# A change to a kernel

A Trainium2 kernel in raw Bass. Each change is traced through the code before it is run; then its result is given, and at the end why.

## The inputs

From the reference program:

~~~python
D_MODEL = 1024
BATCH = 1
SEQ = 1024
DEPTH = 2
DEC_BATCH = 1
DEC_SEQ = 512
PAST_LEN = 128
GRID_W = 64
NA_HEADS = 8
NA_HEAD_DIM = 64
NA_WIN_ROWS = 8
NA_WIN_COLS = 16
NA_W = NA_HEADS * NA_HEAD_DIM
CONV_CH = 512
CONV_WIDTH = 31
MLA_HEADS = 8
MLA_NOPE = 64
MLA_ROPE = 32
MLA_V = 64
Q_LORA = 256
KV_LORA = 128
ROPE_THETA = 10000.0
ATTN_BLOCK = 128
MLA_W = MLA_HEADS * MLA_V
FNET_GROUPS = 4
FNET_GROUP_DIM = 128
FNET_W = FNET_GROUPS * FNET_GROUP_DIM
PLE_DIM = 256
EPS = 1e-6
N_EVEN = (DEPTH + 1) // 2
N_ODD = DEPTH // 2
EVEN_SPLITS = (NA_W, NA_W, NA_W, NA_W, CONV_CH, CONV_CH, CONV_CH)
ODD_SPLITS = (Q_LORA, KV_LORA, MLA_ROPE, MLA_W, FNET_W, FNET_W)
EVEN_IN = sum(EVEN_SPLITS)
ODD_IN = sum(ODD_SPLITS)
kernel_name = "hybrid_natten_conformer_mla_fnet_encoder"
_drawn_inputs = setup_inputs
def setup_inputs(seed: int = 0) -> dict:
    key = jax.random.key(seed)
    ks = jax.random.split(key, 24)
    f32 = jnp.float32
    def nrm(k, shape, fan_in):
        return jax.random.normal(k, shape, f32) * (fan_in ** -0.5)
    def gain(k, shape):
        return 1.0 + 0.02 * jax.random.normal(k, shape, f32)
    return {
        "x_prompt": jax.random.normal(ks[0], (BATCH, SEQ, D_MODEL), f32),
        "x_sample": jax.random.normal(ks[1], (DEC_BATCH, DEC_SEQ, D_MODEL), f32),
        "p_prompt": jax.random.normal(ks[2], (DEPTH, BATCH, SEQ, PLE_DIM), f32),
        "p_sample": jax.random.normal(ks[3], (DEPTH, DEC_BATCH, DEC_SEQ, PLE_DIM), f32),
        "g_pre": gain(ks[4], (DEPTH, D_MODEL)),
        "g_post": gain(ks[5], (DEPTH, D_MODEL)),
        "w_ple": nrm(ks[6], (DEPTH, PLE_DIM, D_MODEL), PLE_DIM),
        "w_ple_gate": nrm(ks[7], (DEPTH, D_MODEL, D_MODEL), D_MODEL),
        "w_in_e": nrm(ks[8], (N_EVEN, D_MODEL, EVEN_IN), D_MODEL),
        "rpb": 0.1 * jax.random.normal(ks[9], (N_EVEN, NA_HEADS, 2 * NA_WIN_ROWS - 1, 2 * NA_WIN_COLS - 1), f32),
        "dw_w": nrm(ks[10], (N_EVEN, CONV_WIDTH, CONV_CH), CONV_WIDTH),
        "dw_b": 0.02 * jax.random.normal(ks[11], (N_EVEN, CONV_CH), f32),
        "cln_g": gain(ks[12], (N_EVEN, CONV_CH)),
        "cln_b": 0.02 * jax.random.normal(ks[13], (N_EVEN, CONV_CH), f32),
        "w_out_e": nrm(ks[14], (N_EVEN, NA_W + CONV_CH, D_MODEL), NA_W + CONV_CH),
        "w_in_o": nrm(ks[15], (N_ODD, D_MODEL, ODD_IN), D_MODEL),
        "q_norm_g": gain(ks[16], (N_ODD, Q_LORA)),
        "kv_norm_g": gain(ks[17], (N_ODD, KV_LORA)),
        "w_uq": nrm(ks[18], (N_ODD, Q_LORA, MLA_HEADS * (MLA_NOPE + MLA_ROPE)), Q_LORA),
        "w_ukv": nrm(ks[19], (N_ODD, KV_LORA, MLA_HEADS * (MLA_NOPE + MLA_V)), KV_LORA),
        "w_out_o": nrm(ks[20], (N_ODD, MLA_W + FNET_W, D_MODEL), MLA_W + FNET_W),
    }
def setup_inputs(seed=0):
    import zlib
    import numpy as np
    out = dict(_drawn_inputs(seed))
    spreads = {}
    factors = {'g_post': 2.951,
     'rpb': 3.265,
     'cln_g': 3.467,
     'cln_b': 3.714,
     'q_norm_g': 8.0,
     'kv_norm_g': 8.0}
    for name, (base, spread) in spreads.items():
        noise = np.random.default_rng([zlib.crc32(name.encode()), seed]).standard_normal(out[name].shape)
        drawn = base * np.exp(spread * noise) if base else spread * noise
        out[name] = __import__('jax').numpy.asarray(drawn.astype(out[name].dtype))
    for name, factor in factors.items():
        out[name] = (out[name] * factor).astype(out[name].dtype)
    return out
~~~

## The kernel

This version passes the check below. Parts that the changes do not touch are left out, as marked.

~~~python
import math
from contextlib import ExitStack
import concourse.bass as bass
from concourse import mybir
import numpy as np
F32 = mybir.dt.float32
F32R = mybir.dt.float32r
ALU = mybir.AluOpType
ACT = mybir.ActivationFunctionType
AX = mybir.AxisListType
P = 128
D = 1024
# ... lines 13 to 17 left out
HALF = 512
# ... lines 19 to 21 left out
PLE = 256
# ... lines 23 to 27 left out
PAIRCOLS = KC * HALF
QCOLS = PAIRCOLS // 4
# ... lines 30 to 37 left out
THREE = ((0, 0), (0, 1), (1, 0))
class Ctx:
# ... lines 40 to 54 left out
    def sem(self, name):
        s = self.nc.alloc_semaphore(name=name)
        self.sems.append(s)
        return s
    def dram(self):
# ... lines 60 to 69 left out
        self.x2 = d("x2", TOK, D)
# ... lines 71 to 74 left out
        self.qs = d("mla_q", HEADS, P, TOK)
        self.kn = d("mla_kn", HEADS, DH, TOK)
# ... lines 77 to 88 stand in the diff
PLE_AT = 214720
SUMS_AT = 229056
class Region:
    def __init__(self, nc, start):
        self.nc, self.at = nc, start
    def sb(self, name, shape, dt=F32):
        off = -(-self.at // 32) * 32
        self.at = off + 4 * math.prod(shape[1:])
        return self.nc.alloc_sbuf_tensor_at(name, list(shape), dt, offset=off)
def tiles_of(ap, t):
    return ap[t * P:(t + 1) * P, :]
def load_quarter(g, sp, n):
    pair = max(i for i in range(len(PAIRS)) if QBASE[i] <= n)
    off = (n - QBASE[pair]) * QCOLS
    if n >= 2:
        sp.wait_ge(g.w_ready, n - 1)
    src = odd_quarter(g, n) if PAIRS[pair][:2] == "o7" else g.wall[WALL.index(PAIRS[pair]), :, off:off + QCOLS]
    sp.dma_start(g.raw[:, n % 2, :], src).then_inc(g.raw_loaded[n % 2], 16)
def split_quarter(g, pool, n):
    pair = max(i for i in range(len(PAIRS)) if QBASE[i] <= n)
    off = (n - QBASE[pair]) * QCOLS
    hi = g.W[0][:, pair % 2, off:off + QCOLS]
    lo = g.W[1][:, pair % 2, off:off + QCOLS]
    raw = g.raw[:, n % 2, :]
    pool.wait_ge(g.raw_loaded[n % 2], 16 * (n // 2 + 1))
    pool.tensor_tensor(hi, raw, g.zero[:, 0:1].broadcast_to([P, QCOLS]), ALU.add).then_inc(g.w_hi, 1)
    pool.wait_ge(g.w_hi, n + 1)
    pool.tensor_tensor(lo, raw, hi.bitcast(F32), ALU.subtract).then_inc(g.w_ready, 1)
def high_quarter(g, act, n):
    pair = max(i for i in range(len(PAIRS)) if QBASE[i] <= n)
    off = (n - QBASE[pair]) * QCOLS
    act.wait_ge(g.raw_loaded[n % 2], 16 * (n // 2 + 1))
    act.copy(g.W[0][:, pair % 2, off:off + QCOLS], g.raw[:, n % 2, :]).then_inc(g.w_hi, 1)
def low_quarter(g, pool, n):
    pair = max(i for i in range(len(PAIRS)) if QBASE[i] <= n)
    off = (n - QBASE[pair]) * QCOLS
    pool.wait_ge(g.w_hi, n + 1)
    pool.tensor_tensor(g.W[1][:, pair % 2, off:off + QCOLS], g.raw[:, n % 2, :],
                       g.W[0][:, pair % 2, off:off + QCOLS].bitcast(F32), ALU.subtract).then_inc(g.w_ready, 1)
# ... lines 128 to 137 left out
def rms_scale(pool, g, ss, n, done, base):
    w = ss.shape[-1]
    pool.tensor_scalar(ss, ss, 1.0 / n, EPS, ALU.mult, ALU.add).then_inc(done, 1)
# ... lines 141 to 146 left out
def project(g, pe, name, fm, order, psum, unit0, free, done, banks=8, width=HALF, step=None):
    for j in range(12):
# ... lines 149 to 151 left out
        for k in range(KC):
# ... lines 153 to 155 left out
            for a, m in THREE:
                if fm:
                    c, b = order[j]
                    mm = pe.matmul(psum[:, u % banks], w_at(g, name, a, k * HALF + c * P, P),
                                   g.XT[m][:, k, b * 512:(b + 1) * 512], start=i == 0, stop=i == 3 * KC - 1)
                else:
                    mm = pe.matmul(psum[:, u % banks, 0:width], g.XT[a][:, k, j * P:(j + 1) * P],
# ... lines 163 to 168 left out
def in_even(g, na, os):
    nc = g.nc
    names = ["u0", "u1", "q", "v", "k", "ga", "gb"]
    sb = g.region(g.after_rows).sb
    stage = sb("ie_stage", [P, 4, HALF])
    stage_hi = sb("ie_stage_hi", [P, 4, HALF], F32R)
    th = sb("ie_tanh", [P, 2, HALF])
# ... lines 176 to 182 left out
    yb = [stage_hi[:, 2].bitcast(F32), stage_hi[:, 3].bitcast(F32), sb("ie_y", [P, HALF])[:]]
    gpre, ss = sb("ie_gpre", [P, KC]), sb("ie_ss", [P, NT])
    first_x = g.region(g.after_rows).sb("ie_x", [P, 4, D])
    x_at = lambda t: first_x[:, t] if t < 4 else g.W_flat[t // 4 - 1][:, 1, t % 4 * D:(t % 4 + 1) * D]
# ... lines 187 to 193 stand in the diff
    for v in range(KC, 3 * KC):
        GROUP_AT.setdefault((2 + (v - KC) // 4, 1 + (v - KC) // 2 % 2 * KC // 2), []).append(v)
# ... lines 196 to 200 left out
    banks = st.enter_context(nc.psum_tensor("ie_ps", [P, 8, HALF], F32))
    ps, ps_n = banks[:, 0:6], banks[:, 6:8]
    ps_c = [banks[:, 5:7].rearrange("p a c -> p (a c)"), banks[:, 7]]
# ... lines 204 to 207 left out
    stored = [g.sem(f"ie_stored{i}") for i in range(4)]
# ... lines 209 to 224 left out
    for kd in kinds:
        by_act.append(by_act[-1] + (kd in ("tanh_u", "copy", "v")))
        by_dve.append(by_dve[-1] + (kd not in ("tanh_u", "v")))
        slot.append(sum(x in ("copy", "gate") for x in kinds[:len(slot)]) if kd in ("copy", "gate") else None)
# ... lines 229 to 235 stand in the diff
    cc, s, rest = 0, 0, 0
    for u, kd in enumerate(kinds):
        for _ in range(3 if kd in ("tanh_u", "v") else 2):
# ... lines 239 to 251 left out
    g.in_even_stored = [(stored[i], lo_out(i, U)) for i in range(4)]
# ... lines 253 to 278 left out
    def _(sp):
# ... lines 280 to 283 left out
        def load_conv(t):
            if t >= 2:
                sp.wait_ge(conv_t, t - 1)
            sp.dma_start(cin[:, t % 2].rearrange("p (c t) -> p c t", c=4),
# ... lines 288 to 293 stand in the diff
                sp.dma_start(g.ident[:], g.c_ident).then_inc(ident_in, 16)
                sp.dma_start(gpre[:], g.g_pre_cols).then_inc(gpre_in, 16)
        for n in range(4):
            sp.dma_start(first_raw(n), g.wall[0, :, n * QCOLS:(n + 1) * QCOLS]).then_inc(w_in[n], 16)
# ... lines 298 to 303 stand in the diff
            for q in range(4):
                if i + 1 < PIDX["out0_a"] and ((0, 2, 4, 6) if i == 0 else (0, 0, 2, 3))[q] == j:
                    os.wait_stored(sp, sum(x < u for x in SUM_LOADS))
# ... lines 307 to 314 left out
            if kd in ("copy", "gate"):
# ... lines 316 to 319 left out
                sp.dma_start(dest(u, 1), stage[:, slot[u] % 4]).then_inc(stored[slot[u] % 4], 16)
# ... lines 321 to 329 left out
            if u == Y0 - 4:
                sp.wait_ge(conv_stored, 16 * 8)
                for i in range(4):
                    sp.wait_ge(hi_stored[i], hi_out(i, U))
                    sp.wait_ge(stored[i], lo_out(i, 60))
# ... lines 335 to 341 left out
    first = lambda part, n: w_at(g, names[0], part, n * QCOLS, QCOLS)
    @g.cur.gpsimd
    def _(pool):
        def mix(j):
# ... lines 346 to 349 left out
            pool.tensor_tensor(at, at, yb[j % 3], ALU.mult).then_inc(mixed, 1)
# ... lines 351 to 359 left out
        for i in range(2):
            pool.sem_inc(g.raw_loaded[i], 32)
# ... lines 362 to 364 left out
        for n in range(4):
            pool.wait_ge(g.w_hi, n + 1)
            pool.tensor_tensor(first(1, n), first_raw(n), first(0, n).bitcast(F32), ALU.subtract).then_inc(g.w_ready, 1)
# ... lines 368 to 387 left out
    def _(act):
# ... lines 389 to 406 left out
        act.activation(x_at(3), x_at(3), ACT.Copy, scale=ss[:, 3:4]).then_inc(last_scaled, 1)
# ... lines 408 to 413 left out
        for u, kd in enumerate(kinds):
# ... lines 415 to 428 left out
                for j in range(2):
                    na.exponents(act, j)
# ... lines 431 to 436 stand in the diff
                w.then_inc(tanhed if kd == "gate" else ev_act, 1)
                if Y0 <= u < Y0 + NT:
# ... lines 439 to 442 left out
                    act.activation(thy, yb[t % 3], ACT.Tanh, scale=2.0).then_inc(y_tanhed, 1)
# ... lines 444 to 451 left out
    def _(dve):
        def scale_rows(b):
            for t in range(4 * b, 4 * b + (4 if b else 3)):
                dve.wait_ge(scaling, 2 * (b + 2) if b else 2 * (t // 2 + 1))
                dve.tensor_scalar(x_at(t), x_at(t), ss[:, t:t + 1], None, ALU.mult).then_inc(scaled, 1)
        def rows_low(v):
            k, b = GROUPS[v]
# ... lines 459 to 466 stand in the diff
        scale_rows(1)
        dve.wait_ge(g.w_ready, 4)
        for p0, p1 in PADS:
            dve.memset(ubuf[:, :, p0:p1], 0.0).then_inc(padded, 1)
        def u_unit(u):
# ... lines 472 to 477 left out
            dve.scalar_tensor_tensor(ubuf[:, cc, UOFF[b]:UOFF[b] + 512], th[:, i % 2], 1.0, ps[:, u % UB],
                                     ALU.add, ALU.mult).then_inc(ev_dve, 1)
        def gate_unit(u):
# ... lines 481 to 483 left out
            if s >= 4:
                dve.wait_ge(stored[s % 4], 16 * (s // 4))
            dve.scalar_tensor_tensor(stage[:, s % 4], th[:, i % 2], 1.0, ps[:, u % UB],
                                     ALU.add, ALU.mult).then_inc(ev_dve, 1)
        def conv_step(cc, s):
# ... lines 489 to 494 left out
            for i in range(2):
# ... lines 496 to 498 left out
                if s == 0:
                    dve.tensor_scalar(out, ubuf[:, cc, at], wconv[:, cc, 0:1], None, ALU.mult).then_inc(taps, 1)
                elif s < TAPS:
                    dve.scalar_tensor_tensor(out, ubuf[:, cc, at.start + s:at.stop + s], wconv[:, cc, s:s + 1], out,
                                             ALU.mult, ALU.add).then_inc(taps, 1)
                else:
                    dve.tensor_scalar(ubuf[:, cc, at], out, 0.5, wconv[:, cc, TAPS:TAPS + 1], ALU.mult, ALU.add).then_inc(taps, 1)
        def low_unit(u):
            sl, n = slot[u] % 4, names[u // 12]
            dve.wait_ge(ev_act, by_act[u + 1])
            if slot[u] >= 4:
                dve.wait_ge(stored[sl], 16 * (slot[u] // 4))
# ... lines 511 to 513 left out
            for at in parts:
                low = dve.scalar_tensor_tensor(dst[at], src[at], SCALE[n], high[at], ALU.mult, ALU.subtract)
            low.then_inc(ev_dve, 1)
        def finish(t):
            y = yb[t % 3]
            dve.wait_ge(y_tanhed, t + 1)
            dve.scalar_tensor_tensor(y, thy, 1.0, y, ALU.add, ALU.mult).then_inc(urow, 1)
        def normalised(t):
            y = yb[t % 3]
            dve.wait_ge(conv_t, t + 1)
            dve.bn_stats(bn[:, t % 2], ps_n[:, t % 2]).then_inc(stats, 1)
# ... lines 525 to 530 stand in the diff
            if t:
                finish(t - 1)
            dve.wait_ge(pooled, 2 * (t + 1))
            if t >= 3:
                dve.wait_ge(mixed, t - 2)
            dve.tensor_scalar(y, ps_n[:, t % 2], mv[:, t % 2, 0:1], mv[:, t % 2, 1:2], ALU.subtract, ALU.mult).then_inc(yrow, 1)
            dve.wait_ge(yrow, 3 * t + 1)
            dve.tensor_tensor(y, y, cln[:, 0], ALU.mult).then_inc(yrow, 1)
            dve.wait_ge(yrow, 3 * t + 2)
            dve.tensor_tensor(y, y, cln[:, 1], ALU.add).then_inc(yrow, 1)
        for u, kd in enumerate(kinds):
# ... lines 542 to 554 left out
            elif kd == "gate":
                if u == U - 1:
                    for j in range(na.FIRST):
                        na.minimum(dve, banks[:, j % 2], j)
# ... lines 559 to 564 left out
    def _(pe):
# ... lines 566 to 572 left out
        def turn_group(v, tiles=range(4)):
            k, b = GROUPS[v]
            pe.wait_ge(scaled, 4 * b + min(tiles[-1] + 1, 3))
            if tiles[-1] == 3:
                pe.wait_ge(last_scaled, 1)
# ... lines 578 to 588 left out
        def before(pe, u):
            if Y0 <= u < Y0 + NT:
                conv_rows(u - Y0)
            if u == U - 1:
# ... lines 593 to 602 stand in the diff
                turn_group(v, tiles)
        for i, n in enumerate(names):
# ... lines 605 to 607 left out
        na.products(pe, banks[:, 0], 2)
    st.close()
NG = NT // 2
class Pipeline:
# ... lines 612 to 618 left out
    def give(self, eng, *names):
        for n in names:
            if self.CREDIT[n]:
                eng.sem_inc(self[n], self.CREDIT[n])
# ... lines 623 to 634 left out
def attention_tail(g, pl, ps_pv, ps_back, pv_sb, sums, rinv, fold, fold_in):
# ... lines 636 to 648 left out
    def dve_norm(dve, h6, q, dst):
        pl.wait(dve, "back", h6 + q + 1)
        pl.wait(dve, "inverted", h6 + q + 1)
        dve.tensor_tensor(dst, ps_back[:, 0:P].rearrange("p (a d) -> p a d", a=2),
                          rinv[:, q % 2].rearrange("p (a o) -> p a o", o=1).broadcast_to([P, 2, DH]),
                          ALU.mult).then_inc(pl["normed"], 1)
# ... lines 655 to 676 left out
        sem = lambda n: g.sem("na_" + n)
# ... lines 678 to 733 left out
def natten(g, even, rows, os):
    nc = g.nc
    with ExitStack() as st:
        region = g.region(g.base)
        sb = lambda name, shape, dt=F32: region.sb("na_" + name, shape, dt)
# ... lines 739 to 755 left out
        sem = lambda n: g.sem("na_" + n)
# ... lines 757 to 771 left out
        def _(sp):
# ... lines 773 to 797 left out
            for h in range(HEADS):
# ... lines 799 to 808 left out
                if h == HEADS - 2:
                    os.wait_stored(sp, os.EARLY)
# ... lines 811 to 819 left out
        def _(pool):
# ... lines 821 to 827 left out
            def split_v(h):
# ... lines 829 to 838 left out
                for i, (b0, b1) in enumerate(((4, 6), (0, 4))):
# ... lines 840 to 843 left out
                    pool.tensor_tensor(part[:, :, :, DH:P], rows(raw)[:, :, b0:b1], part[:, :, :, 0:DH].bitcast(F32),
                                       ALU.subtract).then_inc(vsplit, 1)
# ... lines 846 to 986 left out
        region = g.region(OP_ROWS)
        self.inb = region.sb(f"op{l}_in", [P, 2, 4, HALF])
        self.end = region.at
        before = len(g.sems)
        sem = lambda n: g.sem(f"op{l}_{n}")
# ... lines 992 to 1028 left out
class Ple:
# ... lines 1030 to 1032 left out
        at = g.region(g.after_rows).sb
        self.p = [at(pre + "p_hi", [P, 2, PLE], F32R), at(pre + "p_lo", [P, 2, PLE], F32R)]
        at = g.region(OP_ROWS + 28672).sb
        second = [at(pre + "w_ple_hi1", [P, 2 * HALF], F32R), at(pre + "w_ple_lo1", [P, 2 * HALF], F32R)]
        at = g.region(PLE_AT).sb
# ... lines 1038 to 1041 left out
        sem = lambda n: g.sem(pre + n)
        self.w_in, self.w_split = sem("pw_in"), sem("pw_split")
        self.p_in, self.p_split, self.mm = [sem("pp_in0"), sem("pp_in1")], sem("pp_split"), sem("ple_mm")
# ... lines 1045 to 1058 left out
    def split_rows(self, pool, u):
# ... lines 1060 to 1063 left out
        pool.tensor_tensor(hi, self.p_raw[:, u % 2], self.g.zero[:, 0:1].broadcast_to([P, PLE]), ALU.add).then_inc(self.p_split, 1)
        pool.wait_ge(self.p_split, 2 * u + 1)
        pool.tensor_tensor(lo, self.p_raw[:, u % 2], hi.bitcast(F32), ALU.subtract).then_inc(self.p_split, 1)
# ... lines 1067 to 1069 left out
def out_proj(g, l, rows, ple):
# ... lines 1071 to 1073 left out
    with ExitStack() as st:
        inb, rows_in, side_in, hi, lo = rows.inb, rows.rows_in, rows.side_in, rows.hi, rows.lo
        mix = g.region(rows.end).sb(pre + "mix", [P, 2, HALF])
        region = g.region(rows.end + 8 * D)
        sb = lambda name, shape, dt=F32: region.sb(pre + name, shape, dt)
# ... lines 1079 to 1083 left out
        sem = lambda n: g.sem(pre + n)
# ... lines 1085 to 1089 left out
        stored, x_in, x1_stored = [[sem(f"{n}{i}") for i in range(2)] for n in ("stored", "x_in", "x1_stored")]
# ... lines 1091 to 1093 left out
        def split(kind, t):
# ... lines 1095 to 1115 left out
        def _(sp):
# ... lines 1117 to 1123 left out
            def load_side(t):
                if t >= 8 or l == 0:
                    if l == 0:
                        sp.wait_ge(turned, turn("side", t - 4))
                    else:
                        sp.wait_ge(lo, split("side", t - 4))
# ... lines 1130 to 1132 left out
            for i in range(NT + lag):
# ... lines 1134 to 1146 left out
                if t >= 0:
                    sp.wait_ge(staged, t + 1)
                    sp.dma_start(tiles_of(g.o, t), ost[:, t % 2]).then_inc(stored[t % 2], 16)
# ... lines 1150 to 1152 left out
            def load_x(t):
                s = t % 2
                if t < 2:
                    sp.wait_ge(mixed, NT)
                    sp.wait_ge(stored[s], 16 * NT // 2)
# ... lines 1158 to 1173 left out
        def _(pool):
            def mix_a(t):
# ... lines 1176 to 1179 left out
                pool.tensor_tensor(mix[:, s], inb[:, s, 0], inb[:, s, 1], ALU.mult).then_inc(mixed, 1)
# ... lines 1181 to 1187 left out
            ple.split_rows(pool, 1)
# ... lines 1189 to 1198 left out
        def _(act):
# ... lines 1200 to 1208 left out
            def evict(t):
                src = product_at(t)
                act.wait_ge(mm_done, t + 1)
                if t >= 2:
                    act.wait_ge(stored[t % 2], 16 * (t // 2))
# ... lines 1214 to 1225 left out
            for i in range(2):
                act.wait_ge(stored[i], 16 * NT // 2)
# ... lines 1228 to 1235 left out
        def _(dve):
            def half_lo(kind, t):
# ... lines 1238 to 1240 left out
                dve.wait_ge(hi, split(kind, t))
                dve.tensor_tensor(at(1), src.rearrange("p (k c) -> p k c", c=P), at(0).bitcast(F32), ALU.subtract).then_inc(lo, 1)
            def split_lo(t):
                at = lambda part: g.XT[part][:, :, t * P:(t + 1) * P]
                dve.wait_ge(hi, 2 * NT + t + 1)
                dve.tensor_tensor(at(1), full_at(t).rearrange("p (k c) -> p k c", c=P), at(0).bitcast(F32), ALU.subtract).then_inc(lo, 1)
# ... lines 1247 to 1250 left out
            for step in range(NT + 2):
                if step < NT:
# ... lines 1253 to 1260 left out
                    dve.scalar_tensor_tensor(x1[:, HALF:D], product_at(NT + t), r, gpost[:, HALF:D], ALU.mult, ALU.mult).then_inc(x1_rows, 1)
                    dve.scalar_tensor_tensor(x1[:, 0:HALF], orl[:, s], r, gpost[:, 0:HALF], ALU.mult, ALU.mult).then_inc(x1_rows, 1)
# ... lines 1263 to 1267 left out
        def _(pe):
            def products(c, t, ks, last):
                name = f"out{l}_" + "ab"[c]
                for k in ks:
                    if t == 0 and k % 2 == 0:
                        pe.wait_ge(g.w_ready, QBASE[PIDX[name]] + k // 2 + 1)
                    for a, m in THREE:
# ... lines 1275 to 1278 left out
            def turn_side(t):
# ... lines 1280 to 1282 left out
                if t >= 2:
                    pe.wait_ge(lo, split("side", t - 2))
                rows_turned(pe, rows.side(t), half_at("side", t), g.ident[:], 4).then_inc(turned, 1)
            def side_half(t):
                pe.wait_ge(lo, split("side", t))
# ... lines 1288 to 1293 left out
            def turn_main(t):
                pe.wait_ge(mixed, t + 1)
                if t >= 2:
                    pe.wait_ge(lo, split("main", t - 2))
# ... lines 1298 to 1302 left out
            for t in range(NT):
                if t + 1 < NT:
                    turn_main(t + 1)
                pe.wait_ge(lo, split("main", t))
# ... lines 1307 to 1321 left out
def gate(g, l, ple, od, os, spent):
    nc = g.nc
    pre = f"gt{l}_"
    dst = g.x2 if l == 0 else g.y
    with ExitStack() as st:
        region = g.region(OP_ROWS)
        sb = lambda name, shape, dt=F32: region.sb(pre + name, shape, dt)
        x1 = sb("x1", [P, 3, HALF])
        th = sb("tanh", [P, 2, HALF])
        x2 = sb("x2", [P, 3, HALF])
# ... lines 1332 to 1335 left out
        ps_p = st.enter_context(nc.psum_tensor(pre + "ps_p", [P, 2, HALF], F32))
        ps = st.enter_context(nc.psum_tensor(pre + "ps", [P, 2, HALF], F32))
        ps_t = st.enter_context(nc.psum_tensor(pre + "ps_t", [P, 2, D], F32))
        sem = lambda n: g.sem(pre + n)
        rows_in, gpre_in, x2a_in = [sem(f"rows_in{i}") for i in range(3)], sem("gpre_in"), [sem("x2a_in0"), sem("x2a_in1")]
# ... lines 1341 to 1346 stand in the diff
        g.gate_banks = [(tanhed, U - 1), (x2_rows, 2 * (U - 2) + 1), (tanhed, U), (x2_rows, 2 * (U - 1) + 1)]
        def copy_h(act, t):
# ... lines 1349 to 1357 left out
        def _(sp):
# ... lines 1359 to 1363 left out
            def load(u):
                c, t, s = u // NT, u % NT, u % 3
                if u >= 3:
# ... lines 1367 to 1372 stand in the diff
                sp.wait_ge(stored[t % 3], 16 * (t // 3 + 1))
                if t >= 2:
                    sp.wait_ge(turned, t - 1)
                sp.dma_start(h[:, t % 2, 0:HALF], tiles_of(g.x2, t)[:, 0:HALF]).then_inc(x2a_in[t % 2], 16)
            for u in range(2):
                load(u)
            for u in range(U):
# ... lines 1380 to 1383 left out
                if u == 6:
                    ple.load_weights(sp, 1)
                if u in (9, 13):
                    os.store(sp, os.EARLY + (u - 9) // 4)
                if u in (6, 10):
                    os.load(sp, os.EARLY + (u - 6) // 4, QBASE[PIDX["o7_0"]])
# ... lines 1390 to 1393 left out
                sp.wait_ge(x2_rows, 2 * (u + 1))
                c, t = u // NT, u % NT
                sp.dma_start(tiles_of(dst, t)[:, c * HALF:(c + 1) * HALF], x2[:, u % 3]).then_inc(stored[u % 3], 16)
                if l == 0 and c == 1:
                    load_x2a(t)
            for i in range(3):
                sp.wait_ge(stored[i], 16 * U // 3)
        @g.cur.gpsimd
        def _(pool):
# ... lines 1403 to 1409 left out
            for u in range(2, U):
                ple.split_rows(pool, u)
                if u == 6:
                    pool.wait_ge(ple.mm, 1)
                    pool.wait_ge(tanhed, 1)
                    pool.wait_ge(x2_rows, 1)
                    pool.wait_ge(stored[0], 16)
                    nc.clear_and_free_semaphores(spent)
                if u == 8:
                    ple.split_weights(pool, 1)
                if u in (2, 3, 4, 5):
                    split_quarter(g, pool, second.pop(0))
                if u in (9, 13):
                    os.first_sums(pool, os.EARLY + (u - 9) // 4)
                    os.second_sums(pool, os.EARLY + (u - 9) // 4)
# ... lines 1425 to 1433 left out
        def _(act):
            for done in g.x1_out:
                act.wait_ge(*done)
            for u in range(U + 3):
                if u == 1:
                    g.split_x1(act, NT - 1)
                if u < U:
# ... lines 1441 to 1443 left out
                    elif u >= 2:
                        act.wait_ge(x2_rows, 2 * (u - 2) + 1)
                    act.activation(th[:, u % 2], ps[:, u % 2], ACT.Tanh, scale=0.5).then_inc(tanhed, 1)
                if l == 0 and 1 <= u <= U:
                    v = u - 1
                    act.wait_ge(x2_rows, 2 * (v + 1))
                    act.activation(th[:, v % 2], x2[:, v % 3], ACT.Square, accum_out=ss[:, v // NT, v % NT:v % NT + 1]).then_inc(squared, 1)
# ... lines 1451 to 1453 left out
                if 0 <= u - U + 4 < FIRST_ENTRIES:
                    e = u - U + 4
                    if e == 0:
                        act.wait_ge(ple.mm, NT)
                        act.wait_ge(ple.w_split, 4)
# ... lines 1459 to 1461 left out
        def _(dve):
            def h_row(t):
# ... lines 1464 to 1470 left out
                dve.scalar_tensor_tensor(h[:, t % 2, 0:HALF], h[:, t % 2, 0:HALF], r, gpre[:, 0:HALF], ALU.mult, ALU.mult).then_inc(h_rows, 1)
                dve.scalar_tensor_tensor(h[:, t % 2, HALF:D], x2[:, u % 3], r, gpre[:, HALF:D], ALU.mult, ALU.mult).then_inc(h_rows, 1)
            for u in range(U + 3):
# ... lines 1474 to 1486 stand in the diff
                    h_row(u - NT - 1)
                if 0 <= u - U + 3 < FIRST_ENTRIES:
                    od.low(dve, u - U + 3)
        @g.cur.tensor
        def _(pe):
            def gate_products(u):
# ... lines 1493 to 1501 left out
                for k in range(KC):
                    wait_quarter(g, pe, name, t, k)
                    for a, m in THREE:
# ... lines 1505 to 1508 left out
            def embedding(u):
                c = u // NT
                if u == 0:
# ... lines 1512 to 1517 stand in the diff
                    for a, m in THREE:
                        mm = pe.matmul(ps_p[:, u % 2], ple.p[a][:, u % 2, k * P:(k + 1) * P], ple.w[c][m][:, k * HALF:(k + 1) * HALF],
                                       start=k + a + m == 0, stop=k == PLE // P - 1 and a == 1)
                mm.then_inc(ple.mm, 1)
# ... lines 1522 to 1555 left out
class OddRows:
    def __init__(self, g):
        self.g = g
        at = lambda off, name, *shape, dt=F32: g.region(g.base + off).sb("io_" + name, [P, *shape], dt)
        self.rows = at(0, "rows", KC, TOK)
        self.u = at(49152, "u", 4 * HTOK)
        self.stage, self.th = at(61440, "stage", 4, HALF), at(69632, "tanh", 2, HALF)
# ... lines 1563 to 1569 left out
        sem = lambda n: g.nc.alloc_semaphore(name="io_" + n)
        self.hi, self.lo, self.mm = sem("hi"), sem("lo"), sem("mm")
# ... lines 1572 to 1593 left out
    def low(self, dve, e):
        dve.wait_ge(self.hi, e + 1)
        dve.tensor_tensor(self.part(1, e), self.source(e), self.part(0, e).bitcast(F32), ALU.subtract).then_inc(self.lo, 1)
def odd_quarter(g, n):
# ... lines 1598 to 1600 left out
    if name[0] == "B":
        k, c = int(name[1]) - 1, int(name[2]) - 1
        return g.wall[WALL.index(ODD_PAIRS[group][c]), :, (2 * k + half) * QCOLS:(2 * k + half + 1) * QCOLS]
    return g.odd_sums[group, ODD_SUMS.index(name), :, half * QCOLS:(half + 1) * QCOLS]
class OddSums:
    SLICES, EARLY = 8, 6
    def __init__(self, g):
        self.g = g
        self.raw_in, self.summed, self.stored = [g.nc.alloc_semaphore(name="os_" + n) for n in ("raw_in", "summed", "stored")]
    def load(self, sp, s, w_ready):
        group, k = divmod(s, 4)
        sp.wait_ge(self.g.w_ready, w_ready)
        if s:
            sp.wait_ge(self.stored, 16 * s)
# ... lines 1615 to 1617 left out
    def first_sums(self, pool, s):
        b11, b12, b21, b22 = [self.g.raw_tiles[:, i] for i in range(4)]
        pool.wait_ge(self.raw_in, 32 * (s + 1))
        pool.tensor_tensor(b22, b22, b12, ALU.subtract).then_inc(self.summed, 1)
        pool.wait_ge(self.summed, 4 * s + 1)
        pool.tensor_tensor(b12, b12, b11, ALU.subtract).then_inc(self.summed, 1)
    def second_sums(self, pool, s):
# ... lines 1625 to 1628 left out
        pool.tensor_tensor(b21, b21, b11, ALU.subtract).then_inc(self.summed, 1)
    def store(self, sp, s):
# ... lines 1631 to 1633 left out
        sp.dma_start(dst, self.g.raw_tiles[:]).then_inc(self.stored, 16)
    def wait_stored(self, sp, s):
        if s:
            sp.wait_ge(self.stored, 16 * s)
def in_odd(g, od):
# ... lines 1639 to 1642 left out
    stage, th, rope, ss, tmp, latg = od.stage, od.th, od.rope, od.ss, od.tmp, od.latg
# ... lines 1644 to 1647 left out
    sem = lambda n: g.sem("io_" + n)
# ... lines 1649 to 1652 left out
    kr_stored, lat_in, stored = [sem(f"kr_stored{i}") for i in range(3)], [sem(f"lat_in{i}") for i in range(4)], [sem(f"stored{i}") for i in range(4)]
# ... lines 1654 to 1689 left out
        group, _, x, cols = unit(N)
# ... lines 1691 to 1726 left out
    def _(sp):
        def load_lat(t):
            o = lat_out[t]
            sp.wait_ge(stored[o % 4], 16 * (o // 4 + 1))
# ... lines 1731 to 1738 left out
        def store(o):
            if is_lat(o):
                sp.wait_ge(latent_ops, LAT * (lat_tile(o) + 1))
                sp.dma_start(dest(o), stage[:, o % 4, 0:LATS]).then_inc(stored[o % 4], 16)
# ... lines 1743 to 1747 left out
            sp.dma_start(dest(o), at_stage(o)).then_inc(stored[o % 4], 16)
# ... lines 1749 to 1770 left out
        for i in range(4):
            sp.wait_ge(stored[i], 16 * len(range(i, len(outs), 4)))
    @g.cur.gpsimd
    def _(pool):
# ... lines 1775 to 1784 left out
        for N in range(ODD_UNITS):
            group, i, j, _ = unit(N)
            if N == block_unit(4):
# ... lines 1788 to 1790 left out
                pool.wait_ge(stored[0], 16)
                nc.clear_and_free_semaphores(old)
                pool.sem_inc(g.cleared, 1)
# ... lines 1794 to 2011 left out
        region = g.region(g.base)
        sb = lambda name, shape, dt=F32: region.sb("ml_" + name, shape, dt)
# ... lines 2014 to 2043 left out
        region = g.region(ml.end)
        sb = lambda name, shape, dt=F32: region.sb("mla_" + name, shape, dt)
# ... lines 2046 to 2064 left out
def latent_fnet(g, la, ml, fs):
    nc = g.nc
    st = ExitStack()
    at = g.region(ml.end).sb
    NS = 5
    stage = [at(f"la_stage{i}", [P, TOK]) for i in range(NS)]
    qscale = g.region(g.base + 52224).sb("la_qscale", [P, TOK])
    at = g.region(g.base + 114048).sb
# ... lines 2073 to 2076 left out
    at = g.region(end + 2560).sb
# ... lines 2078 to 2091 left out
    sem = lambda n: g.sem("la_" + n)
    scale_in, mm_done, by_act, by_dve, stored = sem("scale_in"), sem("mm"), sem("by_act"), sem("by_dve"), [sem(f"stored{i}") for i in range(NS)]
    sem = lambda n: g.sem("fn_" + n)
# ... lines 2095 to 2623 left out
        at = lambda off, name, *shape, dt=F32: g.region(g.base + off).sb("bl_" + name, [P, *shape], dt)
# ... lines 2625 to 2630 left out
        self.G, self.x2, self.p_raw = at(101376, "g", 2, HALF), at(105472, "x2", 3, HALF), at(111616, "p_raw", 2, PLE)
        self.th, self.x1 = at(130048, "tanh", 2, HALF), at(134144, "x1", 3, HALF)
# ... lines 2633 to 2635 left out
        sem = lambda n: g.sem("bl_" + n)
        self.side_in, self.main_copied, self.copied = [sem("side_in0"), sem("side_in1")], sem("main_copied"), sem("copied")
        self.gate_in = [sem("gate_in0"), sem("gate_in1")]
        self.hi, self.lo, self.mm = sem("hi"), sem("lo"), sem("mm")
# ... lines 2640 to 2706 left out
        sem = lambda n: g.sem("wb_" + n)
# ... lines 2708 to 2760 left out
    def at(self, w, part, k=None):
        slot, half = divmod(w % 4, 2)
        off = 2 * half * QCOLS
        return self.g.W[part][:, slot, off:off + 2 * QCOLS] if k is None else self.g.W[part][:, slot, off + k * HALF:off + (k + 1) * HALF]
# ... lines 2765 to 2769 left out
def out_and_gate(g, bl, wb):
# ... lines 2771 to 2773 left out
    with ExitStack() as st:
# ... lines 2775 to 2778 left out
        sem = lambda n: g.sem("og_" + n)
# ... lines 2780 to 2782 left out
        rows_in, stored = [sem(f"rows_in{i}") for i in range(3)], [sem(f"stored{i}") for i in range(3)]
        gate_taken, totalled, tanhed, x2_rows = sem("gate_taken"), sem("totalled"), sem("tanhed"), sem("x2_rows")
# ... lines 2785 to 2956 left out
        def _(dve):
# ... lines 2958 to 3023 left out
            def row(e):
# ... lines 3025 to 3030 left out
                x2 = bl.x2[:, s]
# ... lines 3032 to 3123 left out
def build(nc, io, phases=99):
    with ExitStack() as stack:
        g = Ctx(nc, stack)
        g.x, g.y, g.wall, g.dw, g.xt3, g.cln = (io[n] for n in ("x", "y", "wall", "dw", "xt3", "cln"))
        g.lat_g, g.p_fm, g.w_ple = io["lat_g"], io["p_fm"], io["w_ple"]
# ... lines 3129 to 3150 left out
        region = g.region(g.base)
# ... lines 3152 to 3154 left out
        def even_layer():
# ... lines 3156 to 3161 left out
            ple = Ple(g, 0)
# ... lines 3163 to 3175 left out
def lay_out(inputs):
# ... lines 3177 to 3181 left out
    p_fm = np.concatenate([f["p_prompt"][:, 0], f["p_sample"][:, 0]], 1).reshape(2, NT, P, PLE // P, P).transpose(0, 1, 4, 3, 2)
    w_ple = f["w_ple"].reshape(2, PLE // P, P, 2, HALF).transpose(0, 2, 3, 1, 4)
# ... lines 3184 to 3192 left out
    by = {
        "u0": pair(np.concatenate(ublk(0) + ublk(1), 1)), "u1": pair(np.concatenate(ublk(2) + ublk(3), 1)),
        "q": pair(q), "v": pair(v), "k": pair(k), "ga": pair(ga), "gb": pair(gb),
        "lat": pair(np.concatenate([cq, ckv, kr, swap(kr), np.zeros((D, 64), np.float32)], 1)),
        "gc": pair(gc), "f": pair(fi), "gd": pair(gd),
    }
# ... lines 3199 to 3263 left out
~~~

## The check

Each version is built for the chip and then run in the instruction-level simulator with its race detector on. The run must end, and the outputs must be finite and agree with the reference within bounds. A version can fail by a data race, a semaphore race, a deadlock, NaN or inf, wrong values, a read of memory that it has not written, or a refusal by the build. The simulator fills memory that was never written with NaN and refuses most reads of bytes that still belong to an earlier tile. The race detector takes semaphore waits and drains, with what follows from them, as order. Queue order serves between TensorE's matmuls and transposes, except in the row-tile case below; on another engine it does not order a compute instruction's write after an earlier compute instruction's read, whatever the distance. It also counts as data races, when nothing orders them, two engines on one PSUM bank and 32-partition quadrant, reads included; two matmuls from different row tiles of one tiling mode into one bank and quadrant; and two Pool instructions in which different Q7 cores both read or both write the same 16 partitions, the cores being counted from each operand's start partition. A wait on an engine's compute instruction covers its earlier compute instructions. Most reads of SBUF or PSUM bytes last written under another tensor's name are refused, padding included.

## Change 1, to the kernel above

~~~diff
--- before.py
+++ after.py
@@ -77,12 +77,14 @@
         self.kr = d("mla_kr", ROPE, TOK)
         self.vv = d("mla_v", TOK, HALF)
         self.dmix = d("fnet_out", 4, P, TOK)
+        self.embedded = d("embedded", EMBEDDED, P, HALF)
         self.odd_sums = d("odd_sums", 2, 4, P, 2 * QCOLS)
         self.blocks = d("weight_blocks", 2, 7, 2, P, 2 * QCOLS)
     def region(self, start):
         return Region(self.nc, start)
     def sb(self, name, shape, dt=F32):
         return self.stack.enter_context(self.nc.sbuf_tensor(name, shape, dt))
+EMBEDDED = 3
 ROWS_BYTES = 2 * KC * TOK * 4
 EARLY = 204064
 OP_ROWS = 177856
@@ -187,7 +189,17 @@
     first_raw = lambda n: g.raw[:, n] if n < 2 else g.early[:, (n - 2) * QCOLS:(n - 1) * QCOLS]
     ident_in, x_in, gpre_in = g.sem("ident_in"), [g.sem(f"ie_x_in{t}") for t in range(NT)], g.sem("ie_gpre_in")
     zeroed, w_in = g.sem("zeroed"), [g.sem(f"ie_w_in{n}") for n in range(4)]
-    last_scaled, blank = g.sem("ie_last_scaled"), g.sem("ie_blank")
+    last_scaled = g.sem("ie_last_scaled")
+    at = g.region(EARLY + 8 * QCOLS).sb
+    pw = [at("ie_w_ple_hi", [P, 2 * HALF], F32R), at("ie_w_ple_lo", [P, 2 * HALF], F32R)]
+    pp = [at("ie_p_hi", [P, EMBEDDED, PLE], F32R), at("ie_p_lo", [P, EMBEDDED, PLE], F32R)]
+    at = g.region(EARLY + 8 * QCOLS + 8 * HALF).sb
+    pw_raw = at("ie_w_ple_raw", [P, 2 * HALF])
+    pp_raw = g.region(EARLY + 8 * QCOLS + 16 * HALF + 4 * EMBEDDED * PLE).sb("ie_p_raw", [P, EMBEDDED, PLE])
+    embed_in, embed_split, embed_mm, embed_out, g.embed_stored = [
+        g.sem("ie_embed_" + n) for n in ("in", "split", "mm", "out", "stored")]
+    embed_at = [th[:, 0], th[:, 1], yb[2]]
+    EMBED_BANK = (6, 7, 1)
     squared, scaled, scaling, htr, h_hi, h_lo = [g.sem("ie_" + n) for n in ("squared", "scaled", "scaling", "htr", "h_hi", "h_lo")]
     GROUPS = [(k, b) for b in range(NB) for k in range(KC)]
     GROUP_AT = {(0, k): [KC // 2 + k] for k in range(KC // 2)}
@@ -229,7 +241,6 @@
         hi_slot.append(sum(x in ("copy", "v") for x in kinds[:len(hi_slot)]) if kd in ("copy", "v") else None)
     n_tanh = [sum(x in ("tanh_u", "gate") for x in kinds[:i]) for i in range(U + 1)]
     tanh_used = [by_dve[u + 1 + (kd == "tanh_u")] for u, kd in enumerate(kinds) if kd in ("tanh_u", "gate")]
-    WARM = 24
     SUM_LOADS = [18, 30, 33, 42, 45, 54]
     CONV_IN, CONV_LAG = [8, 12, 18, 24], 2
     tap_plan, conv_end = [[] for _ in kinds], []
@@ -288,6 +299,8 @@
                          g.conv[:, :, t * P:(t + 1) * P].rearrange("c p t -> p c t")).then_inc(cin_in[t % 2], 16)
         def load_x(t):
             sp.dma_start(x_at(t), tiles_of(g.x, t)).then_inc(x_in[t], 16)
+        sp.dma_start(pw_raw[:], g.w_ple[0, :, 0]).then_inc(embed_in, 16)
+        sp.dma_start(pp_raw[:], g.p_fm[0, 0:EMBEDDED].rearrange("t p c -> p t c")).then_inc(embed_in, 16)
         for t in range(4):
             load_x(t)
             if t == 1:
@@ -298,6 +311,9 @@
         for t in range(4, NT):
             load_x(t)
         sp.dma_start(wconv[:], g.dw).then_inc(cw_in, 16)
+        for e in range(EMBEDDED):
+            sp.wait_ge(embed_out, e + 1)
+            sp.dma_start(g.embedded[e], embed_at[e]).then_inc(g.embed_stored, 16)
         for u, kd in enumerate(kinds):
             n, j = names[u // 12], u % 12
             i = PIDX[n]
@@ -431,6 +447,8 @@
             act.wait_ge(mm_done, u + 1)
             if kd in ("tanh_u", "gate"):
                 i = n_tanh[u]
+                if i == 0:
+                    act.wait_ge(g.embed_stored, 16 * EMBEDDED)
                 if i >= 2:
                     act.wait_ge(ev_dve, tanh_used[i - 2])
                 w = act.activation(th[:, i % 2], ps[:, u % UB], ACT.Tanh, scale=0.5)
@@ -459,8 +477,16 @@
             dve.wait_ge(h_hi, v + 1)
             dve.scalar_tensor_tensor(g.XT[1][:, k, b * 512:(b + 1) * 512], turned_at(v), gpre[:, k:k + 1],
                                      g.XT[0][:, k, b * 512:(b + 1) * 512].bitcast(F32), ALU.mult, ALU.subtract).then_inc(h_lo, 1)
-        dve.memset(th[:, 0, 0:P], 0.0).then_inc(blank, 1)
+        dve.wait_ge(embed_in, 32)
+        dve.tensor_copy(pw[0][:], pw_raw[:]).then_inc(embed_split, 1)
+        dve.tensor_copy(pp[0][:], pp_raw[:]).then_inc(embed_split, 1)
+        dve.wait_ge(embed_split, 2)
+        dve.tensor_tensor(pp[1][:], pp_raw[:], pp[0][:].bitcast(F32), ALU.subtract).then_inc(embed_split, 1)
+        dve.tensor_tensor(pw[1][:], pw_raw[:], pw[0][:].bitcast(F32), ALU.subtract).then_inc(embed_split, 1)
         scale_rows(0)
+        for e in range(EMBEDDED):
+            dve.wait_ge(embed_mm, e + 1)
+            dve.tensor_copy(embed_at[e], banks[:, EMBED_BANK[e]]).then_inc(embed_out, 1)
         dve.wait_ge(gpre_in, 16)
         for v in range(KC):
             rows_low(v)
@@ -525,6 +551,7 @@
             dve.wait_ge(stats, 2 * t + 1)
             dve.bn_aggr(mv[:, t % 2], bn[:, t % 2]).then_inc(stats, 1)
             if t == 0:
+                dve.wait_ge(g.embed_stored, 16 * EMBEDDED)
                 dve.wait_ge(cln_in, 32)
                 dve.tensor_scalar(cln, cln, 0.25, None, ALU.mult).then_inc(cln_ready, 1)
                 dve.wait_ge(cln_ready, 1)
@@ -593,10 +620,16 @@
                 for j in range(2):
                     pe.wait_ge(ev_dve, by_dve[U - 3 + j])
                     na.products(pe, banks[:, j], j)
+            if u == 1:
+                pe.wait_ge(embed_out, EMBEDDED)
             free(pe, u)
-        pe.wait_ge(blank, 1)
-        for _ in range(WARM):
-            pe.matmul(banks[:, 7, 0:P], th[:, 0, 0:P], th[:, 0, 0:P], start=True, stop=True)
+        for e in range(EMBEDDED):
+            pe.wait_ge(embed_split, 4)
+            for k in range(PLE // P):
+                for a, m in THREE:
+                    mm = pe.matmul(banks[:, EMBED_BANK[e]], pp[a][:, e, k * P:(k + 1) * P], pw[m][:, k * HALF:(k + 1) * HALF],
+                                   start=k + a + m == 0, stop=k == PLE // P - 1 and a == 1)
+            mm.then_inc(embed_mm, 1)
         pe.wait_ge(ident_in, 16)
         for tiles in (range(2), range(2, 4)):
             for v in range(4):
@@ -1341,6 +1374,7 @@
         mm_done, tanhed, x2_rows, squared, pooled = sem("mm"), sem("tanhed"), sem("x2_rows"), sem("squared"), sem("pooled")
         stored = [sem(f"stored{i}") for i in range(3)]
         h_rows, turned, copied = sem("h_rows"), sem("turned"), sem("copied")
+        embedded_in = sem("embedded_in")
         U, AHEAD = 2 * NT, 8
         g.h_copied, g.h_turned, g.gate_mm = (copied, NT), (turned, NT), (mm_done, U)
         g.x2_out = [(s, 16 * U // 3) for s in stored]
@@ -1367,6 +1401,9 @@
                     sp.wait_ge(x2_rows, 2 * (u - 2))
                 cols = slice(c * HALF, (c + 1) * HALF)
                 sp.dma_start(x1[:, s], tiles_of(g.x1, t)[:, cols]).then_inc(rows_in[s], 16)
+                if u < EMBEDDED:
+                    sp.wait_ge(g.embed_stored, 16 * EMBEDDED)
+                    sp.dma_start(x2[:, s], g.embedded[u]).then_inc(embedded_in, 16)
                 if u >= 2:
                     ple.load_rows(sp, u)
             def load_x2a(t):
@@ -1474,13 +1511,17 @@
                 if u < U:
                     s = u % 3
                     dve.wait_ge(tanhed, u + 1)
-                    dve.wait_ge(ple.mm, u + 1)
+                    if u < EMBEDDED:
+                        dve.wait_ge(embedded_in, 16 * (u + 1))
+                    else:
+                        dve.wait_ge(ple.mm, u + 1)
                     dve.wait_ge(rows_in[s], 16 * (u // 3 + 1))
                     if u >= 3:
                         dve.wait_ge(stored[s], 16 * (u // 3))
                         if l == 0:
                             dve.wait_ge(squared, u - 2)
-                    dve.scalar_tensor_tensor(x2[:, s], th[:, u % 2], 1.0, ps_p[:, u % 2], ALU.add, ALU.mult).then_inc(x2_rows, 1)
+                    e = x2[:, s] if u < EMBEDDED else ps_p[:, u % 2]
+                    dve.scalar_tensor_tensor(x2[:, s], th[:, u % 2], 1.0, e, ALU.add, ALU.mult).then_inc(x2_rows, 1)
                     dve.wait_ge(x2_rows, 2 * u + 1)
                     dve.scalar_tensor_tensor(x2[:, s], x2[:, s], 0.5, x1[:, s], ALU.mult, ALU.add).then_inc(x2_rows, 1)
                 if l == 0 and 0 <= u - NT - 1 < NT:
@@ -1512,6 +1553,9 @@
                     pe.wait_ge(*g.rows_split)
                 pe.wait_ge(ple.p_split, 2 * (u + 1))
                 pe.wait_ge(ple.w_split, 2 * (c + 1))
+                if u < EMBEDDED:
+                    pe.sem_inc(ple.mm, 1)
+                    return
                 if u >= 2:
                     pe.wait_ge(x2_rows, 2 * (u - 2) + 1)
                 for k in range(PLE // P):
~~~

### Trace

1. The hunks in order.
 - Ctx: new DRAM `embedded` [3, P, 512]; `EMBEDDED = 3`.
 - in_even declarations: `blank` goes; five `ie_embed_*` semaphores, `pw`, `pp`, `pw_raw`, `pp_raw`, `embed_at`, `EMBED_BANK = (6, 7, 1)`. `WARM` goes.
 - in_even SP: two loads on `embed_in`; three stores on `embed_stored`.
 - in_even ACT: a wait before the first `th` write.
 - in_even DVE: memset of `th` goes; two copies, two subtractions, three evictions. A wait at t == 0.
 - in_even PE: wait at u == 1; the warm loop becomes 3 x 6 matmuls.
 - gate: new semaphore `embedded_in`; SP loads `embedded[u]` into `x2[:, s]`; DVE takes it instead of `ps_p`; PE embedding for u < 3 becomes `pe.sem_inc(ple.mm, 1)`.

2. Addresses. QCOLS = 8*512/4 = 1024, so EARLY + 8*QCOLS = 204064 + 8192 = 212256. `pw[0]` is 212256..216352, `pw[1]` 216352..220448, `pp[0]` 220448..223520, `pp[1]` 223520..226592. `pw_raw` starts at 212256 + 4096 = 216352, exactly `pw[1]`; `pp_raw` starts at 204064 + 8192 + 8192 + 3072 = 223520, exactly `pp[1]`. Trn2's 224 KiB is 229376 bytes, and 226592 is below both that and SUMS_AT = 229056. Other users of this range are in lines left out.

3. Does the aliasing lose the raw data? Both copies read raw first, and `dve.wait_ge(embed_split, 2)` covers them. Each subtraction then reads raw and writes low at the same element addresses in one instruction, and no later line reads raw. The raw bytes come from the two loads, and `embed_in >= 32` needs both in full, so any order of their increments gives the same meaning. Operands are fp32 or F32R in SBUF on VectorE. Closed.

4. Can the PE matmuls start too early or collide in PSUM? They wait `embed_split >= 4`, the last DVE increment. Product e starts with k+a+m == 0 and runs k = 0, 1 over THREE, six matmuls, each 512 fp32 columns in one bank. Banks 6, 7, 1 are distinct, so no group clears another's written bits. DVE evicts e after `embed_mm >= e + 1`; unit 1 on bank 1 is preceded by `pe.wait_ge(embed_out, EMBEDDED)`. DVE's evictions stand before `rows_low`, so turns that wait for DVE's low parts follow them; the bank choice of `turned_at` is in lines left out.

5. Is there a cycle? PE needs only `embed_split`, which DVE gives before `scale_rows(0)`; DVE's evictions then need `embed_mm`; SP needs `embed_out` before the unit loop, after it has issued the x and first weight loads. ACT's first tanh needs `embed_stored >= 48`, which SP's three stores produce. No printed line closes a loop.

6. Are `th` and `yb[2]` overwritten before the stores read them? The first ACT tanh waits for 48, all three stores in full; the second follows on the same queue. DVE waits for 48 at t == 0, before any `tensor_scalar(y, ...)` at t = 2. `th` starts 16384 bytes past after_rows, behind stage and stage_hi, so `first_x` (16384 bytes) does not touch it. Closed by the full-total waits.

7. Gate, PE side. `ple.mm` gets 1, 2, 3 from `sem_inc` and 4 onward from matmuls. A sequencer increment with no wait on that work and no drain before it does not signal completion of earlier engine work, as the Trainium skill's PSUM page states of a trailing nop. Does a waiter need that? For u < 3 no product reads `ple.p` here, so there is nothing to complete. Pool's clear at u == 6 also waits `tanhed >= 1`, which rests on gate product 0 completing, and `x2_rows >= 1`. At u = 3 PE waits `x2_rows >= 3`, and ps_p had no earlier gate user. The counts hold.

8. Gate, SP side, first trips. `for u in range(2): load(u)` runs load(0) and load(1). In load, the `x2_rows` wait stands under `if u >= 3`, so it is skipped. Each trip issues `x1` on `rows_in[s]` and then `sp.dma_start(x2[:, s], g.embedded[u]).then_inc(embedded_in, 16)`. The wait between, `g.embed_stored >= 48`, is already met and says nothing of the previous embedded load. So the loads into x2 slots 0 and 1 are in flight together, on one semaphore.

9. What does DVE wait for? At u = 0 `dve.wait_ge(embedded_in, 16)`, at u = 1 32, at u = 2 48. The Trainium skill's DMA page says a DMA's 16 counts engines finishing independently, that completion is not FIFO per issuing queue, and that two DMAs in flight on one semaphore can let a wait for 16*(k+1) pass before DMA k has landed. With 10 counts from load 0 and 6 from load 1 the value is 16, while load 0 still lacks 6 engines' data.

10. Does another wait at u = 0 cover it? `tanhed >= 1` rests on gate products, not this load. `rows_in[0] >= 16` concerns the x1 load issued before the embedded load, whose completion says nothing of a later DMA. `embed_stored` orders the DRAM write with the load only. So DVE's `scalar_tensor_tensor(x2[:, s], th, 1.0, e, ...)` may read and overwrite x2 slot 0 while the load still writes it. Neighbouring semaphores `rows_in` and `stored` are lists by slot, while `embedded_in` is a single one.

11. The remaining trips: the wait for 32 at u = 1 can be met by counts of load 2 if that is issued by then (its call is in lines left out); the wait for 48 at u = 2 needs all three and is safe. Loads 0 and 1 alone carry the fault.

12. Weighing. The in_even side closes on printed lines. The fault is the intermediate wait on `embedded_in`, which increments from either of two unordered DMAs can meet; the unordered x2 access follows from it. Forecast: the race detector stops on the semaphore race at the gate's first embedded rows.

Verdict before the run: it fails with a semaphore race (chance of passing: 9 in 100).

### Result

The version failed with a semaphore race.

~~~text
SemaphoreRace: DVE (I-9417) waits for semaphore $236 gt0_embedded_in >= 16, which can be met by SP (I-8806) (incremented it to 16) and also by SP (I-8812) (incremented it to 48): on hardware the wait may pass after either.
~~~

## Trying a fix

Steps 8 to 10 found this: the wait is `dve.wait_ge(embedded_in, 16)` at u = 0. I-8806 counts to 16, so load 0; I-8812 to 48, so load 2, which step 11 wrongly clears. Slot totals are needed; `rows_in[s]` supplies them without further semaphores.

~~~diff
--- before.py
+++ after.py
@@ -1375,5 +1375,4 @@
         stored = [sem(f"stored{i}") for i in range(3)]
         h_rows, turned, copied = sem("h_rows"), sem("turned"), sem("copied")
-        embedded_in = sem("embedded_in")
         U, AHEAD = 2 * NT, 8
         g.h_copied, g.h_turned, g.gate_mm = (copied, NT), (turned, NT), (mm_done, U)
@@ -1404,5 +1403,5 @@
                 if u < EMBEDDED:
                     sp.wait_ge(g.embed_stored, 16 * EMBEDDED)
-                    sp.dma_start(x2[:, s], g.embedded[u]).then_inc(embedded_in, 16)
+                    sp.dma_start(x2[:, s], g.embedded[u]).then_inc(rows_in[s], 16)
                 if u >= 2:
                     ple.load_rows(sp, u)
@@ -1512,9 +1511,7 @@
                     s = u % 3
                     dve.wait_ge(tanhed, u + 1)
-                    if u < EMBEDDED:
-                        dve.wait_ge(embedded_in, 16 * (u + 1))
-                    else:
+                    if u >= EMBEDDED:
                         dve.wait_ge(ple.mm, u + 1)
-                    dve.wait_ge(rows_in[s], 16 * (u // 3 + 1))
+                    dve.wait_ge(rows_in[s], 16 * (u // 3 + 2))
                     if u >= 3:
                         dve.wait_ge(stored[s], 16 * (u // 3))
~~~

Each slot's first wait is for 32, the full total of its x1 and embedded loads. The next load of that slot waits for `x2_rows`, hence after DVE's wait, and makes 48. One semaphore goes. The risks are a use of `rows_in` in left-out lines, and an earlier owner of x2's bytes still being read when SP now writes them, which the first race could have hidden. Neither shows in print, so passing is likelier. Chance of passing: 77 in 100.

The patched version passed the check.

The run confirms the patch, though not on a chip. It cures the fault: `rows_in[s]` reaches 32 only with both loads landed. DVE already meant to wait for both before the same instruction, so the patch holds nothing back beyond that. "Slot totals are needed" says too much: one semaphore for each embedded load would serve as well. The totals 16 and 48 give an order of completion, so "so load 2" is likely, not shown; step 11 does name load 2 for the wait for 32. The pass settles the forecast's doubt about left-out lines for the check only.

## Why change 1 failed

The deciding rule is that a wait which counts part of what several unordered DMAs give may pass on any of them. The Trainium skill's DMA page gives the hardware ground: up to 16 engines finish independently, and DMAs in flight on one semaphore can fill each other's count. Before the change DVE took the product from `ps_p` after `ple.mm`, so no load into `x2` existed.

A chip would be harmed too (not run): DVE's `scalar_tensor_tensor` could read and overwrite `x2[:, s]` while its load is still writing.

The trace in hindsight. Steps 8 and 9 decided it: loads in flight together on `embedded_in`, and a wait for 16 that mixed counts can meet. Step 10 rightly ruled out `tanhed`, `rows_in` and `embed_stored` as cover.

Step 11 says too much in "Loads 0 and 1 alone carry the fault": its own clause on the wait for 32 lets load 2 take part. The total of 48 belongs to the last of the three to complete, likely load 2, which puts it beside the first wait as well.

Steps 2, 4 and 11 leaned on left-out lines, so step 12 says too much in "The in_even side closes on printed lines". The patched version passes with the in_even hunks unchanged, which settles the space and bank doubts for the check only.

To carry over. When a change adds several DMA loads on one semaphore, check whether a consumer waits for an intermediate multiple of 16 while a load that the wait does not count can be in flight together with one that it counts. For such loads, one semaphore per load, or the full total of all loads in flight on it, identifies the data. A load ordered after the wait, or after the counted loads have landed, may share the semaphore.
